# A change to a kernel

A Trainium2 kernel in raw Bass. Each change is traced through the code before it is run; then its result is given, and at the end why.

## The inputs

From the reference program:

~~~python
D_MODEL = 2048
BATCH = 1
SEQ = 256
DEPTH = 1
DEC_BATCH = 8
DEC_SEQ = 4
PAST_LEN = 256
PAGE_SIZE = 128
D_MIX = D_MODEL
CONV_CH = D_MIX // 2
CONV_W = 31
N_HEADS = 8
HEAD_DIM = (D_MIX - CONV_CH) // N_HEADS
ATT_W = N_HEADS * HEAD_DIM
ROT_DIM = HEAD_DIM // 4
ROPE_THETA = 500000.0
WINDOWS = (128, 512, 2048)
DILATIONS = (1, 4, 16)
Q_BLOCK = 128
WIN_MAX = max(WINDOWS)
ATT_SCALE = HEAD_DIM ** -0.5
IN_COLS = 2 * CONV_CH + 3 * ATT_W
N_ADA = 6
PEER_HEADS = 8
PEER_NKEYS = 128
PEER_DK = 128
PEER_TOPK = 16
N_EXPERTS = PEER_NKEYS * PEER_NKEYS
TOK_BLOCK = 128
EPS = 1e-6
kernel_name = 'hymba_conformer_dilated_peer_decode_step'
_drawn_inputs = setup_inputs
def setup_inputs(seed: int = 0) -> dict:
    key = jax.random.key(seed)
    ks = jax.random.split(key, 24)
    def nrm(k, shape, scale):
        return jax.random.normal(k, shape, jnp.float32) * scale
    lw = min(WIN_MAX, PAST_LEN)
    return {
        'x_prompt': nrm(ks[0], (BATCH, SEQ, D_MODEL), 1.0),
        'x_sample': nrm(ks[1], (DEC_BATCH, DEC_SEQ, D_MODEL), 1.0),
        'cache_k': nrm(ks[2], (DEPTH, DEC_BATCH, lw, N_HEADS, HEAD_DIM), 1.0),
        'cache_v': nrm(ks[3], (DEPTH, DEC_BATCH, lw, N_HEADS, HEAD_DIM), 1.0),
        'state_conv': nrm(ks[4], (DEPTH, DEC_BATCH, CONV_W - 1, CONV_CH), 0.5),
        'c_prompt': nrm(ks[5], (BATCH, D_MODEL), 1.0),
        'c_sample': nrm(ks[6], (DEC_BATCH, D_MODEL), 1.0),
        'w_ada': nrm(ks[7], (DEPTH, D_MODEL, N_ADA * D_MODEL), 0.1 * D_MODEL ** -0.5),
        'b_ada': nrm(ks[8], (DEPTH, N_ADA * D_MODEL), 0.01),
        'norm1_g': 1.0 + nrm(ks[9], (DEPTH, D_MODEL), 0.02),
        'w_in': nrm(ks[10], (DEPTH, D_MODEL, IN_COLS), D_MODEL ** -0.5),
        'conv_w': nrm(ks[11], (DEPTH, CONV_W, CONV_CH), CONV_W ** -0.5),
        'conv_b': nrm(ks[12], (DEPTH, CONV_CH), 0.01),
        'conv_ln_g': 1.0 + nrm(ks[13], (DEPTH, CONV_CH), 0.02),
        'conv_ln_b': nrm(ks[14], (DEPTH, CONV_CH), 0.01),
        'attn_out_g': 1.0 + nrm(ks[15], (DEPTH, N_HEADS, HEAD_DIM), 0.02),
        'w_out': nrm(ks[16], (DEPTH, D_MIX, D_MODEL), D_MIX ** -0.5),
        'norm2_g': 1.0 + nrm(ks[17], (DEPTH, D_MODEL), 0.02),
        'peer_wq': nrm(ks[18], (DEPTH, D_MODEL, PEER_HEADS * 2 * PEER_DK), D_MODEL ** -0.5),
        'peer_keys': nrm(ks[19], (DEPTH, PEER_HEADS, 2, PEER_NKEYS, PEER_DK), PEER_DK ** -0.5),
        'peer_u': nrm(ks[20], (DEPTH, N_EXPERTS, D_MODEL), D_MODEL ** -0.5),
        'peer_v': nrm(ks[21], (DEPTH, N_EXPERTS, D_MODEL), PEER_HEADS ** -0.5),
        'final_g': 1.0 + nrm(ks[22], (D_MODEL,), 0.02),
    }
def setup_inputs(seed=0):
    import zlib
    import numpy as np
    out = dict(_drawn_inputs(seed))
    spreads = {}
    factors = {'conv_b': 3.907,
     'conv_ln_g': 25.892,
     'conv_ln_b': 52.957,
     'final_g': 22.194,
     'attn_out_g': 18.397,
     'norm2_g': 14.639}
    for name, (base, spread) in spreads.items():
        noise = np.random.default_rng([zlib.crc32(name.encode()), seed]).standard_normal(out[name].shape)
        drawn = base * np.exp(spread * noise) if base else spread * noise
        out[name] = jnp.asarray(drawn.astype(out[name].dtype))
    for name, factor in factors.items():
        out[name] = (out[name] * factor).astype(out[name].dtype)
    return out
~~~

## The kernel

This version passes the check below. Parts that the changes do not touch are left out, as marked.

~~~python
from contextlib import ExitStack
import concourse.bass as bass
from concourse import mybir
F32 = mybir.dt.float32
F32R = mybir.dt.float32r
BF16 = mybir.dt.bfloat16
U32 = mybir.dt.uint32
ALU = mybir.AluOpType
ACT = mybir.ActivationFunctionType
AX_X = mybir.AxisListType.X
P = 128
D = 2048
KC = D // P
SEQ = 256
DB, DS = 8, 4
TS = DB * DS
T = SEQ + TS
NC = 1 + DB
# ... lines 19 to 21 left out
CT = 8
CONV_TURNS = ((0, 1, 2), (3, 4, 5), (6, 7))
CONV_IN_GLU = 14
# ... lines 25 to 30 left out
SCALE = float(E) ** -0.5
EPS = 1e-6
N_ADA = 6
# ... lines 34 to 40 stand in the diff
AHEAD = 2 * GI
AHEAD_TOPK = 10
# ... lines 43 to 57 left out
Q_OUT = Q_QKV + 12
Q_WQ = Q_OUT + KC // 2
# ... lines 60 to 66 stand in the diff
SILU_JOBS = 4
ADA_BESIDE = (0, 1, 0, 1, 0, 1, 0, 1, 0, 0)
# ... lines 69 to 76 left out
K_ID, K_ONE, K_IOTA, K_SEL, K_IO16 = 0, 128, 256, 384, 394
K_EPS = 410
K_HEAD = 411
K_N = K_HEAD + 2 * H - 1
M_CP, M_NP, M_CS, M_NS, M_RC, M_RS, M_PERM = 0, 384, 768, 1056, 1344, 1632, 1920
M_N = M_PERM + P
def layer_kernel(nc, xT_d, cT_d, glu0_d, w_ada_d, w_in_d, w_out_d, w_q_d, keys_d, u_d, v_d, u_rows, v_rows, ck_d, cv_d,
# ... lines 84 to 90 stand in the diff
    def sb(name, shape, dt=F32):
# ... lines 92 to 102 left out
    act_hl = sb("act_hl", [P, KC, 2, T], F32R)
    act_hi, act_lo = act_hl[:, :, 0, :], act_hl[:, :, 1, :]
    x_at = base[0]
    xT = sb("xT", [P, KC, T])
    mods_at = base[0]
# ... lines 108 to 113 stand in the diff
    m_g2 = sb("m_g2", [P, KC, NC])
    m_g5 = sb("m_g5", [P, KC, NC])
    tmp_s = sb("tmp_s", [P, 2, TS])
    small = sb("small", [P, 64])
    peer = base[0]
    c_wide = sb("c_wide", [P, KC, CW])
    ada_row = [sb(f"ada_row{b}", [P, 512]) for b in range(2)]
    zone = base[0]
# ... lines 122 to 146 left out
    hF = at("hF", [P, KC, T], F32, zone + 27136)
# ... lines 148 to 168 left out
    picks = at("picks", [P, 3, H * TOPK], F32, zone + 86784)
# ... lines 170 to 206 stand in the diff
    iota = consts[:, K_IOTA:K_IOTA + NK]
    with ExitStack() as ctx:
        def sem(name):
            return ctx.enter_context(nc.semaphore(name))
        zb = ctx.enter_context(nc.psum_tensor("zb", [P, 4, 512], F32))
        vb = ctx.enter_context(nc.psum_tensor("vb", [P, 4, 512], F32))
# ... lines 213 to 229 left out
        gates_kept = sem("gates_kept")
        ahead_gelu = sem("ahead_gelu")
# ... lines 232 to 295 left out
        spilled = sem("spilled")
# ... lines 297 to 300 left out
        g2_out = [sem(f"g2_out{b}") for b in range(2)]
# ... lines 302 to 306 left out
        w_hi_done = sem("w_hi_done")
        w_ready = sem("w_ready")
# ... lines 309 to 319 stand in the diff
        w_s_ready = sem("w_s_ready")
        w_col_ready = sem("w_col_ready")
        token_used = sem("token_used")
        ys_copied = sem("ys_copied")
        ys_turned = sem("ys_turned")
# ... lines 325 to 333 left out
        def ahead_slot(u):
            return u if u < 4 else (8 if (u - 4) % 8 < 4 else 4) + u % 4
        def over(ap, n):
            return ap.unsqueeze(1).to_broadcast([ap.shape[0], n, ap.shape[1]])
        def load(sp, q, s, dst_src):
# ... lines 339 to 343 left out
            sp.dma_start(raw[s][:, :] if dst_src[0] is None else dst_src[0], dst_src[1]).then_inc(raw_in[s], 16)
        def split_hi(act, q, s):
            act.wait_ge(raw_in[s], 16 * q + 16)
            act.wait_ge(unit_used, 4 * q + s + 1)
            if isinstance(q, int) and q in tiles_before:
                act.wait_ge(ada_used, 8 * tiles_before[q] - 4 + s + 1)
            if isinstance(q, int) and q == Q_PEER:
                act.wait_ge(ahead_used, 2 * AHEAD - 8 + s + 1)
            act.activation(hi[s][:, :], raw[s][:, :], ACT.Copy).then_inc(hi_ready, 1)
        def split_lo(dve, q, s):
            dve.wait_ge(hi_ready, 4 * q + s + 1)
            if isinstance(q, int) and q == Q_PEER:
                dve.wait_ge(ahead_used, 2 * AHEAD - 4 + s + 1)
            if isinstance(q, int) and q == Q_OUT:
                dve.wait_ge(cache_used, 25 + s)
            dve.tensor_tensor(lo[s][:, :], raw[s][:, :], hi[s][:, :].bitcast(F32), ALU.subtract) \
                .then_inc(lo_ready, 1)
# ... lines 361 to 451 left out
        def _(pool):
# ... lines 453 to 503 left out
            pool.wait_ge(prob_ready, len(JOBS))
# ... lines 505 to 519 stand in the diff
            def keep_block(blk):
                pool.wait_ge(g_copied, 4 * blk + 6)
                pool.dma_start(gates_d[blk], stage[blk % 2][:, :, :].rearrange("p i t -> p (i t)")) \
                    .then_inc(g2_out[blk % 2], 16)
                for b in range(2):
                    pool.tensor_copy(G_first[b][:, blk, :].rearrange("p (i t) -> p i t", t=TB),
                                     stage[blk % 2][:, GI * b:GI * b + GI, :]).then_inc(gates_kept, 1)
            pool.wait_ge(picks_copied, 3 * 3)
            for g in range(G_GROUPS):
                pool.wait_ge(g_ready, g + 1)
                for t in range(8 - ON_POOL, 8):
                    c = 8 * g + t
                    last = pool.tensor_scalar(one1[g % 2][:, t, :], iota, i1T[:, c:c + 1], gT[:, c:c + 1],
                                              ALU.is_equal, ALU.mult)
                last.then_inc(one_pool_ready, 1)
                if g % 4 == 1 and g > 4:
# ... lines 536 to 571 stand in the diff
            pool.wait_ge(y_out, 16 * 4)
        @block.scalar
        def _(act):
            def quad_hi(q):
                for s in range(4):
                    split_hi(act, q, s)
# ... lines 578 to 590 left out
            def ada_out(n, b):
# ... lines 592 to 594 left out
                act.activation(ada_row[b][:, :], rows, ACT.Copy).then_inc(row_copied, 1)
# ... lines 596 to 728 left out
            for j in range(KC // 2):
# ... lines 730 to 734 left out
                act.activation(hF[:, 2 * j:2 * j + 2, :], xT[:, 2 * j:2 * j + 2, :], ACT.Square).then_inc(sq_ready, 1)
# ... lines 736 to 741 left out
            def score_copy(j):
# ... lines 743 to 745 left out
                act.activation(s_q[j % 2][:, :, :], vb[:, j % 2, :].rearrange("p (k d) -> p k d", k=4), ACT.Copy) \
# ... lines 747 to 762 stand in the diff
                if j == 2:
                    score_copy(1)
            score_copy(KC // 2 - 1)
            act.activation(s_s[:, :, :], vb[:, 3, :].rearrange("p (k d) -> p k d", k=4), ACT.Copy).then_inc(s_copied, 1)
# ... lines 767 to 770 left out
            def picks_out(tt):
                t0, n = TOK_TILES[tt]
                act.wait_ge(picks_turned, tt + 1)
                for c, dst in enumerate((i1T, i2T, gT)):
                    act.activation(dst[:, t0:t0 + n], zb[:, 2, c * P:c * P + n], ACT.Copy) \
# ... lines 776 to 782 stand in the diff
            gate_exp(0)
# ... lines 784 to 793 left out
            def gate_block(blk, b, first):
                if not first:
                    act.wait_ge(g2_out[b], 8 * blk - 8 * b)
                    act.wait_ge(gates_kept, 2 * blk - 2)
                for k in range(4):
# ... lines 799 to 801 left out
                    out = stage[b][:, :, 8 * k:8 * k + 8].rearrange("p i t -> p t i")
# ... lines 803 to 809 stand in the diff
                b = p % 2
                act.wait_ge(z_sum, p + 3)
                act.activation(gl[b][:, :, :], zs[b][:, :, :], ACT.Gelu).then_inc(gelu_done, 1)
            def round_w(e, pp, par):
                out = w_first[par] if pp == 0 else w_rest[pp - 1]
                act.wait_ge(w_mid, e + 1)
                act.activation(out[:, :, 0, :], w_f[:, :, :], ACT.Copy).then_inc(w_hi_done, 1)
            def weigh_hi(g, pp, par):
                b, out = pp % 2, w_first[par] if pp == 0 else w_rest[pp - 1]
                act.wait_ge(z_sum, PP * (g - 2) + pp + 3)
# ... lines 820 to 835 stand in the diff
            for c in range(1, 6):
                quad_hi(Q_PEER + c)
# ... lines 838 to 843 left out
            for c in range(7, 11):
                quad_hi(Q_PEER + c)
# ... lines 846 to 862 stand in the diff
                act.wait_ge(x2_ready, k + 1)
                act.activation(sq[:, 4 * k:4 * k + 4, :], x2[:, 4 * k:4 * k + 4, :], ACT.Square).then_inc(sq_ready, 1)
# ... lines 865 to 869 left out
        def _(pe):
# ... lines 871 to 873 left out
            def channel_sum(out, src, chunks, done):
                for k in range(chunks):
                    last = pe.matmul(out, ones, src[:, k, :], start=(k == 0), stop=(k == chunks - 1))
                last.then_inc(done, 1)
# ... lines 878 to 880 left out
            def ada_quad(slots, n, b, part):
# ... lines 882 to 884 left out
                for s in range(4):
# ... lines 886 to 888 left out
                    for j in range(2):
                        k = 2 * u + j
                        rows = out[CW * (k % 4):CW * (k % 4) + CW, :]
                        done = pe.matmul(rows, c_wide[:, k, :], tile[:, 512 * j:512 * j + 512], start=(k < 4),
                                         stop=(k >= KC - 4))
                    done.then_inc(ada_used, 1)
            def turn_row(n, b):
                pe.wait_ge(row_copied, n + 3)
                pe.wait_ge(mods_ready, n + 2)
                bank = small_bank(n)
# ... lines 899 to 1062 left out
            def square_sum(j, first, last):
                pe.wait_ge(sq_ready, j + 2)
                for k in range(2):
                    done = pe.matmul(vb[:, 0, 0:T], ones, hF[:, bass.ds(2 * j + k, 1), :], start=(first and k == 0),
# ... lines 1067 to 1094 left out
            q_pair(1)
# ... lines 1096 to 1106 stand in the diff
                q_pair(j)
# ... lines 1108 to 1121 left out
            def ahead(c):
                i, k, u = c // KC, c % KC, c // 8
                if k == 0 and i >= 2:
                    pe.wait_ge(ahead_gelu, i - 1)
                if c % 8 == 0:
                    if u < 4:
# ... lines 1128 to 1135 stand in the diff
                ahead(c)
# ... lines 1137 to 1142 left out
            for g in range(G_GROUPS):
# ... lines 1144 to 1147 left out
                for t in range(8):
# ... lines 1149 to 1157 stand in the diff
                        pe.wait_ge(z_sum, p + 1)
                    pe.wait_ge(lo_ready, 4 * q + s + 5)
                    for j in range(8):
# ... lines 1161 to 1171 stand in the diff
                pe.wait_ge(lo_ready, 4 * q + s + 5)
                for e in range(GI):
# ... lines 1174 to 1202 stand in the diff
            pe.wait_ge(w_ready, PP)
# ... lines 1204 to 1206 left out
            pe.wait_ge(w_ready, 2 * PP)
            for c in range(KC):
# ... lines 1209 to 1225 stand in the diff
            for k in range(KC):
# ... lines 1227 to 1231 left out
        def _(dve):
            steps = [0]
            def mark(ins):
                steps[0] += 1
                return ins.then_inc(dve_step, 1)
# ... lines 1237 to 1439 left out
            with dve.Fori(0, KC // 4) as m:
                for b in range(2):
# ... lines 1442 to 1458 left out
                    dve.tensor_tensor(x, x, tmp_s[:, :, :], ALU.add).then_inc(x1_tile, 1)
# ... lines 1460 to 1480 left out
            for j in range(KC // 2):
                if j >= 3:
# ... lines 1483 to 1488 stand in the diff
                dve.sem_inc(z_free, 2)
            for j in range(KC // 2 - 2, KC // 2):
# ... lines 1491 to 1497 stand in the diff
                s4 = sv[:, r0:r0 + 2 * hn, :].rearrange("n (h p) k -> n h p k", p=2)
                first, second = s4[:, :, 0, :], s4[:, :, 1, :]
# ... lines 1500 to 1557 left out
                dve.tensor_tensor(picks[:, 2, 0:hn * TOPK].rearrange("n (h k) -> n h k", h=hn), g_exp[:, 0:hn, :],
                                  small[:, H:H + hn].unsqueeze(2).to_broadcast([P, hn, TOPK]), ALU.mult) \
                    .then_inc(picks_ready, 1)
# ... lines 1561 to 1567 stand in the diff
                for b in range(2):
# ... lines 1569 to 1573 left out
                    dve.tensor_tensor(one2[b][:, :, :], over(iota, 8),
                                      i2T[:, bass.ds(8 * g, 8)].unsqueeze(2).to_broadcast([P, 8, NK]),
                                      ALU.is_equal).then_inc(one_ready, 1)
# ... lines 1577 to 1583 stand in the diff
                    values, gates = gl_ahead[:, 2 * e:2 * e + 2, :], G_first[par]
                    dve.wait_ge(ahead_gelu, 2 * e + 2)
                    if e:
                        dve.wait_ge(w_ready, e)
                else:
                    values, gates = gl[pp % 2][:, :, :], Gb[par]
                    dve.wait_ge(gelu_done, e - 2 * PP + 1)
                if pp == 0 and gates_wait is None:
                    dve.wait_ge(gates_kept, 2 * TBLKS - 1 + par)
                elif pp == 0:
                    dve.wait_ge(gates_in[par], gates_wait)
                gates = gates[:, :, 2 * TB * pp:2 * TB * pp + 2 * TB].rearrange("p b (e t) -> p e b t", e=2)
                dve.tensor_tensor(w_f[:, :, :].rearrange("p e (b t) -> p e b t", t=TB),
                                  values.rearrange("p e (b t) -> p e b t", t=TB), gates, ALU.mult).then_inc(w_mid, 1)
            def weigh_lo(e, pp, par):
                out = w_first[par] if pp == 0 else w_rest[pp - 1]
# ... lines 1600 to 1643 stand in the diff
            quad_lo(Q_PEER + 1)
# ... lines 1645 to 1656 left out
            for c in range(KC):
                add_sums(Q_PEER + 6 + c // 4, 1, c)
                split_lo(dve, Q_PEER + 7 + c // 4, c % 4)
            weigh(2 * PP + 1, 1, 0, 16)
# ... lines 1661 to 1694 stand in the diff
                q = Q_PEER + NK - 12 + c // 4
                if c < KC - 4:
# ... lines 1697 to 1704 stand in the diff
                last.then_inc(vb_free, 1)
                if c % 4 == 3:
                    dve.wait_ge(vb_free, KC * (NG - 1) + c + 3)
# ... lines 1708 to 1715 left out
def kernel(**a):
# ... lines 1717 to 1736 left out
    for at, v in ((V_G1, a["norm1_g"]), (V_G2, a["norm2_g"]), (V_GF, a["final_g"]), (V_LNG, a["conv_ln_g"]),
                  (V_LNB, a["conv_ln_b"]), (V_CB, a["conv_b"]), (V_AG, a["attn_out_g"]), (V_ADA, a["b_ada"])):
# ... lines 1739 to 1741 left out
    consts = np.zeros((P, K_N), np.float32)
# ... lines 1743 to 1745 left out
    consts[:, K_SEL:K_SEL + NC] = np.tile(np.eye(CW, NC), (P // CW, 1))
# ... lines 1747 to 1792 left out
~~~

## The check

Each version is built for the chip and then run in the instruction-level simulator with its race detector on. The run must end, and the outputs must be finite and agree with the reference within bounds. A version can fail by a data race, a semaphore race, a deadlock, NaN or inf, wrong values, a read of memory that it has not written, or a refusal by the build. The simulator fills memory that was never written with NaN and refuses most reads of bytes that still belong to an earlier tile.

## Change 1, to the kernel above

~~~diff
--- before.py
+++ after.py
@@ -34,7 +34,9 @@
 TOPK = 16
 NK = 128
 TB = 32
-TBLKS = SEQ // TB
+ND = 224
+NGT = T - ND
+TBLKS = ND // TB
 GI = 8
 NG = NK // GI
 PP = GI // 2
@@ -60,7 +62,19 @@
 Q_PEER = Q_WQ + KC // 2
 CW = 32
 KV_PAIRS = 3 * H // 2
-G_GROUPS = SEQ // 8
+G_GROUPS = ND // 8
+AHEAD_BESIDE_G = KC * (AHEAD - AHEAD_TOPK)
+ROWS = 2 * NGT
+def chunk_unit(c):
+    return 5 * c // 4
+def token_unit(t):
+    return (58 if t < TS else 64) + 19 * t // 4
+def chunks_at(n):
+    return [c for c in range(4 * NGT) if chunk_unit(c) == n]
+def tokens_at(n):
+    return [t for t in range(NGT) if token_unit(t) == n]
+def batches_at(n, delay):
+    return [i for i in range(NGT // 8) if chunk_unit(32 * i + 31) + delay == n]
 ON_POOL = 2
 ZB = TS + DS
 JOBS = [(0, 0), (0, 1), (1, 0), (2, 0), (3, 0), (1, 1), (4, 0), (5, 0), (6, 0), (7, 0)]
@@ -84,7 +98,6 @@
                  vecs_d, consts_d, masks_d, y_d, k_out, v_out, conv_out):
     spill_d = nc.dram_tensor("x1_spill", [P, KC * T], F32).ap()
     gates_d = nc.dram_tensor("gates", [TBLKS, P, NK * TB], F32).ap()
-    hs_d = nc.dram_tensor("h_sample", [TS, D], F32).ap()
     base = [16512]
     def at(name, shape, dt, offset):
         return nc.alloc_sbuf_tensor_at(name, shape, dt, offset=offset)
@@ -108,6 +121,7 @@
     mods = sb("mods", [P, N_ADA * KC, NC])
     vecs = sb("vecs", [P, V_N])
     consts = sb("consts", [P, K_N])
+    rs_at = base[0]
     rs = sb("rs", [P, T])
     m_a1 = sb("m_a1", [P, KC, NC])
     m_a2 = sb("m_a2", [P, KC, NC])
@@ -170,37 +184,38 @@
     g_exp = at("g_exp", [P, H, TOPK], F32, zone + 88320)
     si_f = at("si_f", [P, 2 * H, TOPK], BF16, zone + 88832)
     io16 = at("io16", [P, TOPK], BF16, zone + 89344)
-    gl_ahead = at("gl_ahead", [P, AHEAD, SEQ], F32, x_at)
+    gl_ahead = at("gl_ahead", [P, AHEAD, ND], F32, x_at)
     ahead_in = [at(f"ahead_in{k}", [P, UNIT], F32, 16512 + 4 * UNIT * k) for k in range(12)]
     ada_last = [at(f"ada_last{k}", [P, UNIT], F32, zone + (0 if k < 4 else 38400) + 4 * UNIT * k) for k in range(8)]
-    w_first = [at(f"w_first{b}", [P, 2, 2, SEQ], F32R, peer + 4096 * b) for b in range(2)]
-    w_rest = [at(f"w_rest{b}", [P, 2, 2, SEQ], F32R, peer + 8192 + 4096 * b) for b in range(PP - 1)]
-    zs = [at(f"zs{b}", [P, 2, SEQ], F32, peer + 20480 + 2048 * b) for b in range(2)]
-    gl = [at(f"gl{b}", [P, 2, SEQ], F32, peer + 24576 + 2048 * b) for b in range(2)]
-    w_f = at("w_f", [P, 2, SEQ], F32, peer + 28672)
-    acc = at("acc", [P, KC, 2, SEQ], F32, peer + 30720)
-    ug = [at(f"ug{b}", [P, D], F32, peer + 63488 + 8192 * b) for b in range(2)]
-    hb = [at(f"hb{b}", [P, D], F32, peer + 79872 + 8192 * b) for b in range(2)]
-    vg = [at(f"vg{b}", [P, D], F32, peer + 63488 + 8192 * b) for b in range(4)]
-    x2 = at("x2", [P, KC, T], F32, peer + 63488)
-    ys = at("ys", [P, 512], F32, peer + 81920)
-    y_new = at("y_new", [P, KC, TS], F32, peer + 83968)
+    w_first = [at(f"w_first{b}", [P, 2, 2, ND], F32R, peer + 3584 * b) for b in range(2)]
+    w_rest = [at(f"w_rest{b}", [P, 2, 2, ND], F32R, peer + 7168 + 3584 * b) for b in range(PP - 1)]
+    zs = [at(f"zs{b}", [P, 2, ND], F32, peer + 17920 + 1792 * b) for b in range(2)]
+    gl = [at(f"gl{b}", [P, 2, ND], F32, peer + 21504 + 1792 * b) for b in range(2)]
+    w_f = at("w_f", [P, 2, ND], F32, peer + 25088)
+    acc = at("acc", [P, KC, 2, ND], F32, peer + 26880)
+    ug = [at(f"ug{b}", [P, D], F32, peer + (55552, 72192)[b]) for b in range(2)]
+    vg = [at(f"vg{b}", [P, D], F32, peer + 80384 + 8192 * b) for b in range(2)]
+    h_rows = [at(f"h_rows{b}", [ROWS, 2, 512], F32R, (x_at + 14336, peer + 68096)[b]) for b in range(2)]
+    pick = at("pick", [ROWS, NGT], F32R, peer + 96768)
+    ys = at("ys", [P, 512], F32, peer + 63744)
+    y_kept = at("y_kept", [P, 4, P], F32, peer + 65792)
+    x2 = at("x2", [P, KC, T], F32, peer + 72192)
+    y_new = at("y_new", [P, KC, NGT], F32, peer + 55552)
     one1 = [at(f"one1_{b}", [P, 8, NK], F32, peer + 4096 * b) for b in range(2)]
     one2 = [at(f"one2_{b}", [P, 8, NK], F32, peer + 8192 + 4096 * b) for b in range(2)]
     stage = [at(f"stage{b}", [P, NK, TB], F32, peer + (16384, 51712)[b]) for b in range(2)]
-    G_first = [at(f"G_first{b}", [P, TBLKS, GI * TB], F32, peer + 79872 + 8192 * b) for b in range(2)]
-    Gb = [at(f"Gb{b}", [P, TBLKS, GI * TB], F32, x_at + 8192 * b) for b in range(2)]
+    G_first = [at(f"G_first{b}", [P, TBLKS, GI * TB], F32, peer + 80384 + 7168 * b) for b in range(2)]
+    Gb = [at(f"Gb{b}", [P, TBLKS, GI * TB], F32, x_at + 7168 * b) for b in range(2)]
     i1T = at("i1T", [P, T], F32, mods_at)
     i2T = at("i2T", [P, T], F32, mods_at + 4 * T)
     gT = at("gT", [P, T], F32, mods_at + 8 * T)
     small_at = mods_at + 4 * N_ADA * KC * NC + 4 * V_CW
-    e_f = at("e_f", [P, TS], F32, small_at)
-    idx = at("idx", [P, TS], U32, small_at + 128)
-    hid_s = at("hid_s", [P, TS], F32, small_at + 256)
-    hid_8 = at("hid_8", [P, 8], F32, small_at + 768)
-    w_s = at("w_s", [P, TS], F32, small_at + 384)
-    w_col = [at(f"w_col{b}", [P, TS], F32, small_at + 512 + 128 * b) for b in range(2)]
-    hs_rows = at("hs_rows", [TS, D], F32, zone + 45568)
+    e_f = at("e_f", [P, NGT], F32, small_at)
+    idx = at("idx", [P, NGT], U32, small_at + 256)
+    hid_s = at("hid_s", [P, NGT], F32, small_at + 512)
+    w_s = at("w_s", [P, NGT], F32, small_at + 768)
+    w_col = [at(f"w_col{b}", [P, TS], F32, small_at + 1024 + 128 * b) for b in range(2)]
+    hid_4 = at("hid_4", [P, 4 * NGT], F32, rs_at)
     fin = at("fin", [P, KC, T], F32, x_at)
     assert zone + 91264 <= nc.sbuf_usable_end
     ident, ones = consts[:, K_ID:K_ID + P], consts[:, K_ONE:K_ONE + P]
@@ -309,11 +324,12 @@
         vb_free = sem("vb_free")
         hs_turned = sem("hs_turned")
         hs_copied = sem("hs_copied")
-        hs_out = sem("hs_out")
+        hs_split = sem("hs_split")
+        spread = sem("spread")
+        ys_kept = sem("ys_kept")
         idx_ready = sem("idx_ready")
         ug_in = [sem(f"ug_in{b}") for b in range(2)]
-        hb_in = [sem(f"hb_in{b}") for b in range(2)]
-        vg_in = [sem(f"vg_in{b}") for b in range(4)]
+        vg_in = [sem(f"vg_in{b}") for b in range(2)]
         dots_done = sem("dots_done")
         hid_kept = sem("hid_kept")
         hid_gelu = sem("hid_gelu")
@@ -505,15 +521,10 @@
             pool.dma_start(keysT[:, :, :], keys_d).then_inc(keys_in, 16)
             pool.wait_ge(h_split, 3)
             pool.dma_start(spill_d, xT[:, :, :].rearrange("p k t -> p (k t)")).then_inc(spilled, 16)
-            pool.wait_ge(hs_copied, 1)
-            pool.dma_start(hs_d, hs_rows[:, :]).then_inc(hs_out, 16)
             def gather(dst, rows_d, t, done):
                 pool.indirect_dma_start(out=dst[:, :], out_offset=None, in_=rows_d,
                                         in_offset=bass.IndirectOffsetOnAxis(ap=idx[:, t:t + 1], axis=0)) \
                     .then_inc(done, 16)
-            def u_token(t):
-                gather(ug[t % 2], u_rows, t, ug_in[t % 2])
-                pool.dma_start(hb[t % 2][:, :], hs_d[t:t + 1, :].to_broadcast([P, D])).then_inc(hb_in[t % 2], 16)
             def load_gates(g):
                 src = gates_d[:, :, GI * TB * g:GI * TB * (g + 1)].rearrange("b p x -> p b x")
                 pool.dma_start(Gb[g % 2][:, :, :], src).then_inc(gates_in[g % 2], 16)
@@ -536,36 +547,33 @@
                     keep_block(g // 4 - 1)
             keep_block(TBLKS - 1)
             for b in range(2):
-                pool.wait_ge(g2_out[b], 16 * (TBLKS // 2))
+                pool.wait_ge(g2_out[b], 16 * ((TBLKS + 1 - b) // 2))
             pool.wait_ge(ahead_used, 2 * AHEAD)
             pool.wait_ge(gates_kept, 2 * TBLKS)
             pool.memset(acc[:, :, :, :], 0.0).then_inc(acc_zero, 1)
+            pool.wait_ge(idx_ready, 1)
+            for t in range(2):
+                gather(ug[t], u_rows, t, ug_in[t])
             pool.wait_ge(w_ready, PP)
             load_gates(2)
             pool.wait_ge(w_ready, 2 * PP)
             load_gates(3)
-            pool.wait_ge(idx_ready, 1)
-            pool.wait_ge(hs_out, 16)
-            u_token(0)
-            u_token(1)
-            for g in range(2, NG - 1):
-                if g + 2 < NG:
-                    pool.wait_ge(w_ready, PP * g + PP)
-                    load_gates(g + 2)
-                for i in range(4):
-                    t = 4 * (g - 2) + i
-                    if t + 2 < TS:
-                        pool.wait_ge(dots_done, t + 1)
-                        u_token(t + 2)
-                if g == 9:
-                    pool.wait_ge(dots_done, TS)
-                    for t in range(4):
-                        gather(vg[t], v_rows, t, vg_in[t])
-                if 10 <= g < 14:
-                    for t in range(8 * (g - 10) + 4, min(8 * (g - 10) + 12, TS)):
-                        pool.wait_ge(token_used, t - 3)
-                        gather(vg[t % 4], v_rows, t, vg_in[t % 4])
-            pool.wait_ge(ys_turned, 1)
+            for t in range(2):
+                gather(vg[t], v_rows, t, vg_in[t])
+            for g in range(2, NG - 2):
+                pool.wait_ge(w_ready, PP * g + PP)
+                load_gates(g + 2)
+                for n in range(32 * (g - 2), 32 * (g - 1)):
+                    for c in chunks_at(n):
+                        t = c // 4
+                        if c % 4 == 3 and t + 2 < NGT:
+                            pool.wait_ge(dots_done, c + 1)
+                            gather(ug[t % 2], u_rows, t + 2, ug_in[t % 2])
+                    for t in tokens_at(n):
+                        if t + 2 < NGT:
+                            pool.wait_ge(token_used, t + 1)
+                            gather(vg[t % 2], v_rows, t + 2, vg_in[t % 2])
+            pool.wait_ge(token_used, NGT)
             pool.dma_start(x2[:, :, :].rearrange("p k t -> p (k t)"), spill_d).then_inc(x1_in, 16)
             pool.wait_ge(v_out_done, 16)
             pool.wait_ge(k_out_done, 16)
@@ -747,16 +755,20 @@
                     .then_inc(s_copied, 1)
             for j in range(KC // 2):
                 b = j % 2
+                if j == 2:
+                    act.wait_ge(spilled, 16)
+                    act.wait_ge(hs_turned, 1)
+                    for b2 in range(2):
+                        act.activation(h_rows[b2][:, :, :], vb[:, 2 * b2:2 * b2 + 2, :], ACT.Copy).then_inc(hs_copied, 1)
+                    for r in (0, NGT):
+                        last = act.activation(pick[r:r + NGT, :], ident[r:r + NGT, r:r + NGT], ACT.Copy)
+                    last.then_inc(hs_copied, 1)
                 if j < KC // 2 - 1:
                     quad_hi(Q_WQ + 1 + j)
                 else:
                     act.wait_ge(unit_used, 4 * Q_PEER + 4)
                 if j == 1:
                     last_mods(ADA_LAST - 1)
-                if j == 2:
-                    act.wait_ge(hs_turned, 1)
-                    act.activation(hs_rows[:, :].rearrange("t (b d) -> t b d", b=4), vb[0:TS, :, :], ACT.Copy) \
-                        .then_inc(hs_copied, 1)
                 act.activation(qpT[:, 2 * j:2 * j + 2, :], zb[:, 2 * b:2 * b + 2, 0:T], ACT.Copy).then_inc(qp_copied, 1)
                 if j >= 2:
                     score_copy(j - 2 if j == 2 else j - 1)
@@ -776,7 +788,7 @@
                         .then_inc(picks_copied, 1)
             def ahead_out(i):
                 act.wait_ge(ahead_used, 2 * i + 2)
-                act.activation(gl_ahead[:, i, :], zb[:, i % 2, 0:SEQ], ACT.Gelu).then_inc(ahead_gelu, 1)
+                act.activation(gl_ahead[:, i, :], zb[:, i % 2, 0:ND], ACT.Gelu).then_inc(ahead_gelu, 1)
             act.wait_ge(spilled, 16)
             for i in range(2):
                 ahead_out(i)
@@ -803,7 +815,8 @@
                     act.activation(out, rows, ACT.Copy).then_inc(g_copied, 1)
                     if g in ahead_ends:
                         ahead_out(AHEAD_TOPK + ahead_ends.index(g))
-            ahead_ends = [(16 * n + 15) // 3 for n in range(AHEAD - AHEAD_TOPK)]
+            ahead_ends = [min(g for g in range(G_GROUPS) if AHEAD_BESIDE_G * (g + 1) // G_GROUPS >= KC * (n + 1))
+                          for n in range(AHEAD - AHEAD_TOPK)]
             for blk in range(TBLKS):
                 gate_block(blk, blk % 2, blk < 2)
             def gelu(p):
@@ -820,16 +833,37 @@
                 act.activation(gl[b][:, :, :], zs[b][:, :, :], ACT.Gelu).then_inc(gelu_done, 1)
                 act.wait_ge(w_mid, PP * g + pp + 1)
                 act.activation(out[:, :, 0, :], w_f[:, :, :], ACT.Copy).then_inc(w_hi_done, 1)
+            def keep_sums():
+                act.activation(ys[:, :], vb[:, 2, :], ACT.Copy).then_inc(ys_copied, 1)
+            def beside(n):
+                for i in batches_at(n, 3):
+                    act.wait_ge(hid_kept, i + 1)
+                    act.activation(hid_s[:, 8 * i:8 * i + 8], hid_s[:, 8 * i:8 * i + 8], ACT.Gelu).then_inc(hid_gelu, 1)
+                if n == token_unit(TS - 1) + 2:
+                    act.wait_ge(token_used, TS)
+                    keep_sums()
+                if n == token_unit(TS - 1) + 5:
+                    act.wait_ge(ys_turned, 1)
+                    act.activation(y_kept[:, :, :].rearrange("p k t -> p (k t)"), vb[:, 2, :], ACT.Copy).then_inc(ys_kept, 1)
+                if n == token_unit(NGT - 1) + 2:
+                    act.wait_ge(token_used, NGT)
+                    keep_sums()
+            def quad_beside(q, n):
+                for s in range(4):
+                    beside(n + s)
+                    split_hi(act, q, s)
             def u_quad(q, g, pp, par):
                 quad_hi(q + 1)
                 weigh_hi(g, pp, par)
             def body(g, par):
-                q = Q_PEER + 8 * g - 4
-                u_quad(q, g + 1, 0, 1 - par)
+                q, n = Q_PEER + 8 * g - 4, 32 * (g - 2)
+                quad_beside(q + 1, n)
+                weigh_hi(g + 1, 0, 1 - par)
                 for c in range(4):
-                    quad_hi(q + 2 + c)
+                    quad_beside(q + 2 + c, n + 4 + 4 * c)
                 for pp in range(1, PP):
-                    u_quad(q + 4 + pp, g + 1, pp, 1 - par)
+                    quad_beside(q + 5 + pp, n + 16 + 4 * pp)
+                    weigh_hi(g + 1, pp, 1 - par)
             quad_hi(Q_PEER)
             for e in range(PP + 1):
                 round_w(e, e % PP, e // PP)
@@ -846,17 +880,8 @@
             round_w(2 * PP + 1, 1, 0)
             u_quad(Q_PEER + 10, 2, 2, 0)
             u_quad(Q_PEER + 11, 2, 3, 0)
-            with act.Fori(1, 5) as m:
-                body(2 * m, 0)
-                body(2 * m + 1, 1)
-            act.wait_ge(hid_kept, TS // 8)
-            act.activation(hid_s[:, :], hid_s[:, :], ACT.Gelu).then_inc(hid_gelu, 1)
-            with act.Fori(5, 7) as m:
-                body(2 * m, 0)
-                body(2 * m + 1, 1)
-            act.wait_ge(token_used, TS)
-            act.activation(ys[:, :], vb[:, 2, :], ACT.Copy).then_inc(ys_copied, 1)
-            body(NG - 2, 0)
+            for g in range(2, NG - 1):
+                body(g, g % 2)
             for c in range(3):
                 quad_hi(Q_PEER + NK - 11 + c)
             for k in range(4):
@@ -1096,11 +1121,13 @@
             pe.wait_ge(h_ready, 8)
             pe.wait_ge(mods_ready, ADA_TILES + 2)
             for k in range(KC):
-                last = pe.transpose(vb[0:TS, k // 4, P * (k % 4):P * (k % 4) + P], hF[:, k, SEQ:T], ident)
+                for r in (0, NGT):
+                    last = pe.matmul(vb[r:r + NGT, k // 4, P * (k % 4):P * (k % 4) + P], hF[:, k, ND:T], ident,
+                                     start=True, stop=True)
             last.then_inc(hs_turned, 1)
             pe.wait_ge(keys_in, 16)
             q_pair(2)
-            pe.wait_ge(hs_copied, 1)
+            pe.wait_ge(hs_split, 2)
             key_scores(0)
             key_scores(1)
             for j in range(3, KC // 2):
@@ -1128,8 +1155,8 @@
                         pe.wait_ge(first_in[u], 32)
                     else:
                         pe.wait_ge(tile_here[u % 8], 16 * (ADA_TILES + (u - 4) // 8) + 16)
-                done = pe.matmul(zb[:, i % 2, 0:SEQ], ahead_in[ahead_slot(u)][:, P * (c % 8):P * (c % 8) + P],
-                                 hF[:, k, 0:SEQ], start=(k == 0), stop=(k == KC - 1))
+                done = pe.matmul(zb[:, i % 2, 0:ND], ahead_in[ahead_slot(u)][:, P * (c % 8):P * (c % 8) + P],
+                                 hF[:, k, 0:ND], start=(k == 0), stop=(k == KC - 1))
                 if c % 8 == 7:
                     done.then_inc(ahead_used, 1)
             for c in range(5 * KC):
@@ -1149,9 +1176,9 @@
                     last = pe.matmul(vb[:, 2 * b + t // 4, NK * (t % 4):NK * (t % 4) + NK], one1[b][:, t, :],
                                      one2[b][:, t, :], start=True, stop=True)
                 last.then_inc(g_ready, 1)
-                for c in range(3 * g, 3 * g + 3):
+                for c in range(AHEAD_BESIDE_G * g // G_GROUPS, AHEAD_BESIDE_G * (g + 1) // G_GROUPS):
                     ahead(AHEAD_TOPK * KC + c)
-            def u_quad(q, p, pp):
+            def u_quad(q, p, pp, n=None):
                 for s in range(4):
                     bank = 2 * (pp % 2) + s // 2
                     if s % 2 == 0:
@@ -1161,11 +1188,13 @@
                         k = 8 * (s % 2) + j
                         w_h, w_l = hi[s][:, j * P:(j + 1) * P], lo[s][:, j * P:(j + 1) * P]
                         if k == KC - 1:
-                            pe.matmul(zb[:, bank, 0:SEQ], w_l, act_hl[:, k, 0, 0:SEQ], start=False, stop=False)
-                        last = pe.matmul(zb[:, bank, :], w_h, act_hl[:, k, :, 0:SEQ], start=(k == 0), stop=(k == KC - 1))
+                            pe.matmul(zb[:, bank, 0:ND], w_l, act_hl[:, k, 0, 0:ND], start=False, stop=False)
+                        last = pe.matmul(zb[:, bank, 0:2 * ND], w_h, act_hl[:, k, :, 0:ND], start=(k == 0), stop=(k == KC - 1))
                         if k < KC - 1:
-                            last = pe.matmul(zb[:, bank, 0:SEQ], w_l, act_hl[:, k, 0, 0:SEQ], start=False, stop=False)
+                            last = pe.matmul(zb[:, bank, 0:ND], w_l, act_hl[:, k, 0, 0:ND], start=False, stop=False)
                     last.then_inc(unit_used, 1)
+                    if n is not None:
+                        beside(n + s)
             def v_unit(q, g, c, par):
                 s, bank = c % 4, c % 2
                 pe.wait_ge(vb_free, KC * g + c + 1)
@@ -1174,29 +1203,52 @@
                     v_h, v_l = hi[s][:, P * e:P * e + P], lo[s][:, P * e:P * e + P]
                     w = w_first[par] if e < 2 else w_rest[e // 2 - 1]
                     if e == GI - 1:
-                        pe.matmul(vb[:, bank, 0:SEQ], v_l, w[:, e % 2, 0, :], start=False, stop=False)
-                    last = pe.matmul(vb[:, bank, :], v_h, w[:, e % 2, :, :], start=(e == 0), stop=(e == GI - 1))
+                        pe.matmul(vb[:, bank, 0:ND], v_l, w[:, e % 2, 0, :], start=False, stop=False)
+                    last = pe.matmul(vb[:, bank, 0:2 * ND], v_h, w[:, e % 2, :, :], start=(e == 0), stop=(e == GI - 1))
                     if e < GI - 1:
-                        last = pe.matmul(vb[:, bank, 0:SEQ], v_l, w[:, e % 2, 0, :], start=False, stop=False)
+                        last = pe.matmul(vb[:, bank, 0:ND], v_l, w[:, e % 2, 0, :], start=False, stop=False)
                 last.then_inc(unit_used, 1)
-            def sample_token(t, b, first=False, final=False):
+            def spread_row(c):
+                if c == 0:
+                    pe.wait_ge(hs_copied, 3)
+                else:
+                    pe.wait_ge(dots_done, c)
+                t, j = c // 4, c % 4
+                pe.matmul(vb[:, 3, :], pick[:, t:t + 1].to_broadcast([ROWS, P]), h_rows[j // 2][:, j % 2, :],
+                          start=True, stop=True).then_inc(spread, 1)
+            def value_token(t):
+                b = t % 2
+                if t == TS:
+                    pe.wait_ge(ys_kept, 1)
                 pe.wait_ge(w_col_ready, t + 1)
-                pe.wait_ge(vg_in[b], 4 * (t - b) + 16)
+                pe.wait_ge(vg_in[b], 8 * (t - b) + 16)
                 for j in range(4):
-                    last = pe.matmul(vb[TS * j:TS * j + TS, 2, :], w_col[b % 2][:, :], vg[b][:, 512 * j:512 * j + 512],
-                                     start=first, stop=final)
+                    last = pe.matmul(vb[TS * j:TS * j + TS, 2, :], w_col[b][:, :], vg[b][:, 512 * j:512 * j + 512],
+                                     start=(t % TS == 0), stop=(t % TS == TS - 1))
                 last.then_inc(token_used, 1)
-            def body(g, par, token=None, first=False, final=False):
-                q, p = Q_PEER + 8 * g - 4, PP * (g - 1)
-                u_quad(q, p, 0)
+            def turn_sums(i):
+                pe.wait_ge(ys_copied, i + 1)
+                for kk in range(4):
+                    last = pe.transpose(vb[:, 2, P * kk:P * kk + P], ys[:, P * kk:P * kk + P], ident)
+                last.then_inc(ys_turned, 1)
+            def beside(n):
+                for c in chunks_at(n):
+                    spread_row(c)
+                for t in tokens_at(n):
+                    value_token(t)
+                if n == token_unit(TS - 1) + 4:
+                    turn_sums(0)
+                if n == token_unit(NGT - 1) + 4:
+                    turn_sums(1)
+            def body(g, par):
+                q, p, n = Q_PEER + 8 * g - 4, PP * (g - 1), 32 * (g - 2)
+                u_quad(q, p, 0, n)
                 pe.wait_ge(w_ready, PP * g + PP)
                 for c in range(KC):
                     v_unit(q + 1 + c // 4, g, c, par)
-                    if token is not None and c % 2 == 1:
-                        i = c // 2
-                        sample_token(token + i, i % 4, first and i == 0, final and i == 7)
+                    beside(n + 4 + c)
                 for pp in range(1, PP):
-                    u_quad(q + 4 + pp, p + pp, pp)
+                    u_quad(q + 4 + pp, p + pp, pp, n + 16 + 4 * pp)
             pe.wait_ge(ahead_gelu, AHEAD)
             u_quad(Q_PEER, 0, 0)
             pe.wait_ge(g_copied, G_GROUPS + 2)
@@ -1209,17 +1261,8 @@
                 v_unit(Q_PEER + 6 + c // 4, 1, c, 1)
             u_quad(Q_PEER + 10, 2, 2)
             u_quad(Q_PEER + 11, 3, 3)
-            for g in range(2, 10):
+            for g in range(2, NG - 1):
                 body(g, g % 2)
-            body(10, 0, 0, True)
-            body(11, 1, 8)
-            body(12, 0, 16)
-            body(13, 1, 24, False, True)
-            pe.wait_ge(ys_copied, 1)
-            for kk in range(4):
-                last = pe.transpose(vb[:, 3, P * kk:P * kk + P], ys[:, P * kk:P * kk + P], ident)
-            last.then_inc(ys_turned, 1)
-            body(NG - 2, 0)
             pe.wait_ge(w_ready, PP * NG)
             for c in range(KC):
                 v_unit(Q_PEER + NK - 12 + c // 4, NG - 1, c, 1)
@@ -1483,6 +1526,12 @@
                     best_keys(j - 3 if j == 3 else j - 2)
                 if j == 3:
                     best_keys(1)
+                if j == 2:
+                    for b2 in range(2):
+                        dve.wait_ge(hs_copied, b2 + 1)
+                        rest = h_rows[b2][NGT:ROWS, :, :]
+                        dve.tensor_tensor(rest, vb[NGT:ROWS, 2 * b2:2 * b2 + 2, :], rest.bitcast(F32), ALU.subtract) \
+                            .then_inc(hs_split, 1)
                 if j < KC // 2 - 1:
                     quad_lo(Q_WQ + 1 + j)
                 dve.wait_ge(qp_copied, j + 1)
@@ -1491,7 +1540,6 @@
                 best_keys(j)
             dve.wait_ge(s_copied, KC // 2 + 1)
             best_rows([(r, 32 + r) for r in range(4)], s_s, KC // 2)
-            dve.wait_ge(hs_out, 16)
             mark(dve.tensor_copy(io16[:, :], consts[:, K_IO16:K_IO16 + TOPK]))
             for tt, hn in enumerate(TOPK_HEADS):
                 r0 = TOPK_ROWS[tt]
@@ -1561,7 +1609,7 @@
             dve.wait_ge(mods_ready, ADA_TILES + 2)
             mark(dve.tensor_scalar(m_g5[:, :, :], m_g5[:, :, :], 1.0, None, ALU.add))
             dve.wait_ge(picks_copied, 3 * 3)
-            mark(dve.scalar_tensor_tensor(e_f[:, :], i1T[:, SEQ:T], float(NK), i2T[:, SEQ:T], ALU.mult, ALU.add))
+            mark(dve.scalar_tensor_tensor(e_f[:, :], i1T[:, ND:T], float(NK), i2T[:, ND:T], ALU.mult, ALU.add))
             settle()
             dve.tensor_copy(idx[:, :], e_f[:, :]).then_inc(idx_ready, 1)
             with dve.Fori(0, G_GROUPS // 2) as i:
@@ -1577,7 +1625,7 @@
             def add_halves(q, p, pp):
                 b = pp % 2
                 dve.wait_ge(unit_used, 4 * q + 8)
-                halves = zb[:, 2 * b:2 * b + 2, :].rearrange("p e (h t) -> p e t h", h=2)
+                halves = zb[:, 2 * b:2 * b + 2, 0:2 * ND].rearrange("p e (h t) -> p e t h", h=2)
                 dve.tensor_reduce(zs[b][:, :, :], halves, AX_X, ALU.add).then_inc(z_sum, 1)
             def weigh(e, pp, par, gates_wait):
                 if isinstance(e, int) and e < 2 * PP:
@@ -1600,44 +1648,60 @@
                 dve.wait_ge(w_hi_done, e + 1)
                 dve.tensor_tensor(out[:, :, 1, :], w_f[:, :, :], out[:, :, 0, :].bitcast(F32), ALU.subtract) \
                     .then_inc(w_ready, 1)
-            def dot(t, i):
-                b = i % 2
-                dve.wait_ge(ug_in[b], 8 * (t - b) + 16)
-                dve.wait_ge(hb_in[b], 8 * (t - b) + 16)
-                dve.tensor_tensor_reduce(ug[b][:, :], ug[b][:, :], hb[b][:, :], 1.0, 0.0, ALU.mult, ALU.add,
-                                         hid_8[:, i:i + 1]).then_inc(dots_done, 1)
+            def dot(c):
+                t, j = c // 4, c % 4
+                b = t % 2
+                if j == 0:
+                    dve.wait_ge(ug_in[b], 8 * (t - b) + 16)
+                dve.wait_ge(spread, c + 1)
+                u = ug[b][:, 512 * j:512 * j + 512]
+                dve.tensor_tensor_reduce(u, u, vb[:, 3, :], 1.0, 0.0, ALU.mult, ALU.add, hid_4[:, c:c + 1]) \
+                    .then_inc(dots_done, 1)
             def column(t):
-                if not isinstance(t, int) or t >= 2:
+                dve.wait_ge(w_s_ready, t // 8 + 1)
+                if t >= 2:
                     dve.wait_ge(token_used, t - 1)
-                dve.tensor_scalar(w_col[t % 2][:, :], iota[:, 0:TS], consts[:, K_IOTA + t:K_IOTA + t + 1],
+                dve.tensor_scalar(w_col[t % 2][:, :], iota[:, 0:TS], consts[:, K_IOTA + t % TS:K_IOTA + t % TS + 1],
                                   w_s[:, t:t + 1], ALU.is_equal, ALU.mult).then_inc(w_col_ready, 1)
-            def u_quad(q, g, pp, par, gates_wait, token=None):
-                for s in range(3):
+            def beside(n):
+                for c in chunks_at(n):
+                    dot(c)
+                for i in batches_at(n, 0):
+                    dve.wait_ge(dots_done, 32 * i + 32)
+                    dve.tensor_reduce(hid_s[:, 8 * i:8 * i + 8],
+                                      hid_4[:, 32 * i:32 * i + 32].rearrange("p (t j) -> p t j", j=4), AX_X, ALU.add) \
+                        .then_inc(hid_kept, 1)
+                for i in batches_at(n, 6):
+                    dve.wait_ge(hid_gelu, i + 1)
+                    dve.tensor_tensor(w_s[:, 8 * i:8 * i + 8], hid_s[:, 8 * i:8 * i + 8],
+                                      gT[:, ND + 8 * i:ND + 8 * i + 8], ALU.mult).then_inc(w_s_ready, 1)
+                for t in tokens_at(n + 2):
+                    column(t)
+            def u_quad(q, g, pp, par, gates_wait, n=None):
+                for s in range(4):
+                    if s == 3:
+                        add_halves(q, PP * (g - 2) + pp, pp)
+                    if n is not None:
+                        beside(n + s)
                     split_lo(dve, q + 1, s)
-                    if s == 1 and token is not None:
-                        dot(*token)
-                add_halves(q, PP * (g - 2) + pp, pp)
-                split_lo(dve, q + 1, 3)
                 weigh(PP * g + pp, pp, par, gates_wait)
                 weigh_lo(PP * g + pp, pp, par)
             def add_sums(q, g, c):
                 dve.wait_ge(unit_used, 4 * q + c % 4 + 5)
                 dve.tensor_tensor(acc[:, c, :, :], acc[:, c, :, :],
-                                  vb[:, c % 2, :].rearrange("p (h t) -> p h t", h=2), ALU.add).then_inc(vb_free, 1)
-            def body(g, par, tokens=None, columns=None):
-                q = Q_PEER + 8 * g - 4
+                                  vb[:, c % 2, 0:2 * ND].rearrange("p (h t) -> p h t", h=2), ALU.add).then_inc(vb_free, 1)
+            def body(g, par):
+                q, n = Q_PEER + 8 * g - 4, 32 * (g - 2)
                 gates_wait = 8 * (g + 1 - (1 - par))
-                u_quad(q, g + 1, 0, 1 - par, gates_wait, None if tokens is None else (tokens, 4 * par))
+                u_quad(q, g + 1, 0, 1 - par, gates_wait, n)
                 for c in range(KC):
-                    if columns is not None and c % 2 == 0:
-                        column(columns + c // 2)
                     add_sums(q + 1 + c // 4, g, c)
+                    beside(n + 4 + c)
                     split_lo(dve, q + 2 + c // 4, c % 4)
                 for pp in range(1, PP):
-                    u_quad(q + 4 + pp, g + 1, pp, 1 - par, gates_wait,
-                           None if tokens is None else (tokens + pp, 4 * par + pp))
+                    u_quad(q + 4 + pp, g + 1, pp, 1 - par, gates_wait, n + 16 + 4 * pp)
             quad_lo(Q_PEER)
-            dve.wait_ge(g2_out[0], 16 * (TBLKS // 2))
+            dve.wait_ge(g2_out[0], 16 * ((TBLKS + 1) // 2))
             for e in range(PP + 1):
                 weigh(e, e % PP, e // PP, None)
                 weigh_lo(e, e % PP, e // PP)
@@ -1661,34 +1725,28 @@
             weigh_lo(2 * PP + 1, 1, 0)
             for pp in range(2, PP):
                 u_quad(Q_PEER + 8 + pp, 2, pp, 0, 16)
-            with dve.Fori(0, 4) as m:
-                body(2 * m + 2, 0, 8 * m)
-                body(2 * m + 3, 1, 8 * m + 4)
-                dve.wait_ge(dots_done, 8 * m + 8)
-                dve.tensor_copy(hid_s[:, bass.ds(8 * m, 8)], hid_8[:, :]).then_inc(hid_kept, 1)
-                dve.wait_ge(hid_kept, m + 1)
-            dve.wait_ge(hid_gelu, 1)
-            dve.tensor_tensor(w_s[:, :], hid_s[:, :], gT[:, SEQ:T], ALU.mult).then_inc(w_s_ready, 1)
-            dve.wait_ge(w_s_ready, 1)
-            for g in range(10, 14):
-                body(g, g % 2, None, 8 * (g - 10))
-            def residual_samples():
-                dve.wait_ge(ys_turned, 1)
+            for g in range(2, NG - 2):
+                body(g, g % 2)
+            def residual_gathered():
+                dve.wait_ge(ys_turned, 2)
                 dve.wait_ge(x1_in, 16)
                 for j in range(4):
-                    y = vb[:, 3, :].rearrange("p (k j t) -> p j k t", k=4, j=4)[:, j]
-                    mark(dve.tensor_tensor(y_new[:, 4 * j:4 * j + 4, :].rearrange("p k (b s) -> p k b s", b=DB),
+                    y = y_kept[:, :, TS * j:TS * j + TS]
+                    mark(dve.tensor_tensor(y_new[:, 4 * j:4 * j + 4, 0:TS], y,
+                                           m_g5[:, 4 * j:4 * j + 4, 0:1].to_broadcast([P, 4, TS]), ALU.mult))
+                    y = vb[:, 2, :].rearrange("p (k j t) -> p j k t", k=4, j=4)[:, j]
+                    mark(dve.tensor_tensor(y_new[:, 4 * j:4 * j + 4, TS:NGT].rearrange("p k (b s) -> p k b s", b=DB),
                                            y.rearrange("p k (b s) -> p k b s", b=DB),
                                            m_g5[:, 4 * j:4 * j + 4, 1:NC].unsqueeze(3).to_broadcast([P, 4, DB, DS]),
                                            ALU.mult))
                 settle()
-                mark(dve.tensor_tensor(x2[:, :, SEQ:T], x2[:, :, SEQ:T], y_new[:, :, :], ALU.add))
-            residual_samples()
+                mark(dve.tensor_tensor(x2[:, :, ND:T], x2[:, :, ND:T], y_new[:, :, :], ALU.add))
+            residual_gathered()
             body(NG - 2, 0)
             mark(dve.tensor_tensor(acc[:, :, 0, :], acc[:, :, 0, :], acc[:, :, 1, :], ALU.add))
             settle()
             for k in range(KC):
-                mark(dve.scalar_tensor_tensor(x2[:, k, 0:SEQ], acc[:, k, 0, :], m_g5[:, k, 0:1], x2[:, k, 0:SEQ],
+                mark(dve.scalar_tensor_tensor(x2[:, k, 0:ND], acc[:, k, 0, :], m_g5[:, k, 0:1], x2[:, k, 0:ND],
                                               ALU.mult, ALU.add))
             settle()
             for c in range(KC):
@@ -1697,8 +1755,8 @@
                     split_lo(dve, q + 1, c % 4)
                 dve.wait_ge(unit_used, 4 * q + c % 4 + 5)
                 for h in range(2):
-                    last = dve.scalar_tensor_tensor(x2[:, c, 0:SEQ], vb[:, c % 2, SEQ * h:SEQ * h + SEQ], m_g5[:, c, 0:1],
-                                                    x2[:, c, 0:SEQ], ALU.mult, ALU.add)
+                    last = dve.scalar_tensor_tensor(x2[:, c, 0:ND], vb[:, c % 2, ND * h:ND * h + ND], m_g5[:, c, 0:1],
+                                                    x2[:, c, 0:ND], ALU.mult, ALU.add)
                     if h == 0:
                         mark(last)
                         settle()
~~~

### Trace

1. Hunks in order.
- Constants: ND=224, NGT=64, ROWS=128, TBLKS=7, G_GROUPS=28, AHEAD_BESIDE_G=96, plus unit schedules.
- `hs_d` is dropped and `rs_at` named.
- SBUF map: new `h_rows`, `pick`, `y_kept`, `hid_4`; resized `gl_ahead`, `w_*`, `zs`, `acc`, `Gb`, `G_first`; moved `ug`, `vg`, `x2`, `ys`, `y_new`.
- Semaphores: `hs_split`, `spread`, `ys_kept` come; `hs_out`, `hb_in` go; `vg_in` falls to 2.
- Pool: gathers follow unit numbers.
- ACT: `h_rows` and `pick` copies, `beside`, unrolled bodies.
- PE: 64-row turns twice, `spread_row` in vb bank 3, `value_token` and `turn_sums` in bank 2.
- DVE: `h_rows` residue, `dot`, `column`, residual of 64 tokens.

2. Space, from `peer`. `zone` = peer+2048+4096 = peer+6144.
- `w_first` 0–7168, `w_rest` to 17920, `zs` to 21504, `gl` to 25088, `w_f` to 26880, `acc` (28672 bytes) to 55552, `ug[0]` to 63744, `ys` to 65792, `y_kept` to 67840.
- `h_rows[1]` 68096–72192, `ug[1]` to 80384, `vg` to 96768, `pick` to 97024.
- The asserted limit is zone+91264 = peer+97408, so 384 bytes remain.
- `stage[1]` is 51712–68096 and ends where `h_rows[1]` begins.
- `gl_ahead` and `Gb` both end at x_at+14336, where `h_rows[0]` begins; it ends at x_at+18432, the end of `xT`.

3. Do `h_rows` and `pick` land on live bytes? `h_rows[0]` covers `xT`; ACT first runs `act.wait_ge(spilled, 16)` and `hs_turned`, and PE turned only after `h_ready, 8`. `h_rows[1]` is zone+61952–66048, across `ada_last[5]` and `[6]`; PE passed `mods_ready, ADA_TILES + 2` before `hs_turned`, so those tiles are consumed. Other zone tenants are in omitted lines and prove nothing.

4. Does the new ACT wait at j=2 close a cycle? PE's turn follows `q_pair(1)` and needs mods from `last_mods` at ACT j=1. `q_pair(2)` uses quad Q_WQ+2, split at ACT j=1. DVE's j=2 wait precedes only its Q_WQ+3 split. No later ACT work is needed, so no cycle appears.

5. Operands of the split. PE writes h.T at partitions 0–63 and 64–127. ACT rounds all 128 rows to float32r; DVE writes `vb - hi` in rows 64–127, one PSUM input, both inputs starting at partition 64. While DVE reads banks 0–1, ACT reads 2–3. PE's `hs_split, 2` covers both before `key_scores(0)` rewrites vb. `pick` holds an identity twice, so a broadcast column sums hi and lo of row t.

6. Gates loop. `keep_block` fires at g=5, 9, ..., 25 for blocks 0–5, then 6. Stores: four even, three odd; `(7+1-b)//2` gives 4 and 3. `gates_kept` ends at 14, and weighing asks 13+par. `ahead_ends` gives 4, 9, 13, 18, 23, 27, all distinct. PE at g=9 starts i=12 and waits `ahead_gelu` 11, supplied by ACT at g=4. PE at g=18 starts i=14 and waits 13, supplied at g=13. No cycle.

7. Does the spread/dot pair deadlock or race? chunk_unit: 0, 1, 2, 3, 5, ..., 318; one chunk per unit at most. PE writes bank 3 after `dots_done, c`; DVE reads after `spread, c + 1`. `ug[t%2]` is refilled after `dots_done` 4t+4. DVE at unit n comes after PE's unit n in the v phase, and PE depends only on DVE at earlier units. `add_halves` at s=3 needs unit matmuls that precede that unit's `beside` on PE. Closed.

8. Batches. i=0: dots end at unit 38, GELU at 41, `w_s` at 44; column 0 is at 56. i=4: unit 198, `w_s` 204; column 32 at 214. i=7: unit 318, `w_s` 324; column 56 at 328. DVE's read of `hid_4` waits `dots_done` 32i+32; the Trainium skill's VectorE page says the DRAIN after each op does not make a same-engine read after write safe. `hid_4` takes 1024 of the 1152 bytes of `rs`.

9. Tokens. Units run 58 to 205, then 216 to 363. `column(t)` waits `token_used` t-1, so its slot is free. `vg_in` 8(t-b)+16 gives 16, 16, 32, matching the gathers. Each 32-token group starts with start=True once in each quadrant of bank 2; bank 3's starts cannot clear it, because the Trainium skill's PSUM page bounds a clear to one bank. ACT copies `ys` at 207, PE turns at 209, ACT keeps at 210, and token 32 at 216 waits `ys_kept`. The second copy is at 365 and its turn at 367, inside body 13 (352–383), before DVE's `ys_turned, 2`.

10. Pool's mixed order: for g=3 it waits `w_ready` 16, met at the end of DVE's body 2; the token first needed in body 3, at unit 35, was gathered seven units before. `load_gates` covers groups 2–15; `gates_wait` for group 15 is 112, seven loads. Closed.

11. Output. `x2` overlies `ug[1]` and `vg`; Pool waits `token_used, NGT`, which follows all dots. `y_new` overlies `ug[0]`, last read by DVE's dots; DVE waits `ys_turned, 2`, which follows all of them. Transposed column 32j+t of block kk is feature chunk 4j+kk, matching `y_kept` and `y_new`. Prompt tokens 224–255 use gate column 0. `x2` moves against `sq`, whose address is omitted.

12. Small scratch: `e_f` through `w_col` now take 1280 bytes from `vecs`+4·V_CW, against 800 before. Convolution weights alone are 31×8×4 = 992 bytes. Does it reach `consts`? The order after V_CW and V_N are in omitted lines; a following b_ada of 384 bytes would make 1376. This stays open and is the main doubt.

13. Numbers: matmul outputs are 448 columns, within a bank; halves use `0:2 * ND` in `add_halves` and `add_sums`, and `ND * h:ND * h + ND` in the last group. The 224-token views split as 7×32. No reader keeps 256.

14. Weighing: every printed handoff closes. The riskiest new access is the bank 3 spread rewritten 256 times, closed by `pe.wait_ge(dots_done, c)`. Omitted layout (step 12) leaves doubt; the forecast is a pass.

Verdict before the run: it passes the check (chance of passing: 71 in 100).

### Result

The version failed with a data race.

~~~text
RaceCondition: Single-core race (core 0)
WRITE(w_rest2_178) without proper synchronization with prior op READ(stage0_200) which is Pool instruction #174, but this WRITE is only synchronized with Pool instructions through #173.
Prior Instruction I-1619 :  PL TensorCopy out=[dt.float32@G_first1_203_set+1536:[[1792, 128], [1, 256]]] in=[dt.float32@stage0_200_set+256:[[4096, 128], [1, 256]]]  update:S[gates_kept]++1
Current Instruction I-21814 : DVE TensorTensor wait:S[w_hi_done]>=4 out=[dt.float32r@w_rest2_178_set+224:[[896, 128], [448, 2], [1, 224]]] in=[dt.float32@w_f_183_set:[[448, 128], [1, 448]], dt.float32@w_rest2_178_set:[[896, 128], [448, 2], [1, 224]]] op=AluOpType.subtract  update:S[w_ready]++1
~~~

## Trying a fix

The WRITE is DVE's `weigh_lo(3, 3, 0)` (`w_hi_done` 4) into `w_rest[2]`, peer+14336 to 17920. The prior READ is Pool #174, the copy into `G_first[1]` at +1536, block 6 of `keep_block`; it reads `stage[0][:, 8:16, :]`, peer+17408 to 18432. That copy is the fourteenth `gates_kept`. `weigh` for par 0 waits for `2 * TBLKS - 1 + par`, 13, so only #173 is ordered; 14 is first asked at e=4. With eight blocks the last one used `stage[1]`, off the weights. `TBLKS = ND // TB` makes seven, so it uses `stage[0]`, under `w_rest[2]`. The wait on `g2_out[0]` covers the store, not the copy. DVE must see both last copies before its first weight. Waiting there also covers `w_f`, `zs` and ACT's halves through `w_mid`; moving buffers would not fit the tight map.

~~~diff
--- before.py
+++ after.py
@@ -1638,5 +1638,5 @@
                     dve.wait_ge(gelu_done, e - 2 * PP + 1)
                 if pp == 0 and gates_wait is None:
-                    dve.wait_ge(gates_kept, 2 * TBLKS - 1 + par)
+                    dve.wait_ge(gates_kept, 2 * TBLKS)
                 elif pp == 0:
                     dve.wait_ge(gates_in[par], gates_wait)
~~~

The first weighing now waits for all 14 counts, so Pool #174 precedes every write to `w_rest[2]`. Pool reaches its last copy after `g_copied` 30 and needs no weight for it, so no cycle arises; the count is the final one, and Pool's own wait already asks for it. No space changes. The remaining risk is a second fault hidden behind this one, chiefly the small scratch beyond the convolution weights, `x2` against `sq`, or the gathered-token schedule. Chance of passing: 80 in 100.

The patched version passed the check.

The pass confirms that waiting for 14 copies closes the race; the patched version was not run on a chip. It gives up the overlap of the last copy with the weights of e = 0 to 2. "DVE must see both last copies before its first weight" is too strong: for #174, before `w_rest[2]` suffices. `w_f` and ACT's halves miss #174's bytes; `zs` follows e = 4. "Would not fit" is unproven.

## Why change 1 failed

Reuse of a buffer must be ordered after its last read. The rule is the message's, and the Trainium skill's overview calls unsynchronised concurrent access a real hazard. Before the change, a wait for 15 covered every copy out of `stage[0]`.

On a chip the copy likely finishes during e = 0 to 2 (not run), but no instruction guarantees it.

The trace in hindsight. Step 6 went wrong. It wrote "`gates_kept` ends at 14, and weighing asks 13+par" and went on; both counts are right, but it did not ask which copy 13 leaves pending or which buffer that copy reads. The wait guards reuse of the stage as well as `G_first`.

Step 2 listed `w_rest` to 17920 and the end of `stage[1]`, but never placed `stage[0]` at 16384 to 32768. Those figures, with 6 % 2 = 0, show the overlap.

Step 14's "every printed handoff closes" is therefore false. Its open doubt, the scratch growth of step 12, is unchanged in the patched version, so it caused no failure.

To carry over. When a change alters the number of blocks in a rotation of buffers, or moves what lies over them, recompute which buffer the last blocks use, and check that a wait short of the final count does not leave a read of bytes that are about to be reused.
